# A change to a kernel

A Trainium2 kernel in raw Bass. Each change is traced through the code before it is run; then its result is given, and at the end why.

## The inputs

From the reference program:

~~~python
D_MODEL = 2048
BATCH = 1
SEQ = 256
DEPTH = 2
N_EVEN = (DEPTH + 1) // 2
N_ODD = DEPTH // 2
A_HEAD_DIM = 64
A_HEADS = D_MODEL // 128
A_KV_HEADS = A_HEADS // 8
A_WIDTH = A_HEADS * A_HEAD_DIM
A_KV_WIDTH = A_KV_HEADS * A_HEAD_DIM
WINDOW = 128
A_BLOCK = 128
ROPE_THETA = 10000.0
B_HEAD_DIM = 128
B_HEADS = (D_MODEL // 2) // B_HEAD_DIM
B_WIDTH = B_HEADS * B_HEAD_DIM
B_CHUNK = 16
LB_FLOOR = 1e-30
C_HEAD_DIM = 128
C_HEADS = D_MODEL // C_HEAD_DIM
C_WIDTH = C_HEADS * C_HEAD_DIM
C_BLOCK = 128
EVEN_SPLITS = [A_WIDTH, A_KV_WIDTH, A_KV_WIDTH, A_WIDTH, B_WIDTH, B_WIDTH, B_WIDTH, B_WIDTH]
EVEN_IN = sum(EVEN_SPLITS)
EVEN_MIX = A_WIDTH + B_WIDTH
ODD_IN = 4 * C_WIDTH
EPS = 1e-6
DEPTH_2 = 1
CHUNK = 64
MIX_WIDTH = D_MODEL
SSD_HEAD_DIM = 64
SSD_INNER = MIX_WIDTH // 2
SSD_HEADS = SSD_INNER // SSD_HEAD_DIM
SSD_GROUPS = 2
SSD_STATE = 128
SSD_CONV = 4
SSD_CONV_DIM = SSD_INNER + 2 * SSD_GROUPS * SSD_STATE
FOX_HEAD_DIM = 64
Q_BLOCK = 128
PEER_HEADS = 8
def setup_inputs(seed=0):
    out = dict(first_inputs(seed))
    for name, value in second_inputs(seed + 1).items():
        if name != "x":
            out[name + "_2"] = value
    return out
def setup_inputs(seed=0):
    import zlib
    import numpy as np
    out = dict(_drawn_inputs(seed))
    spreads = {}
    factors = {'q_norm_a': 8.0,
     'k_norm_a': 8.0,
     'sinks_a': 27.459,
     'g_norm_b': 3.469,
     'ln_odd': 2.881,
     'conv_b_2': 2.722,
     'ssd_norm_w_2': 18.788,
     'ln2_w_2': 16.911,
     'lnf_w_2': 7.884,
     'ln1_w_2': 4.268}
    for name, (base, spread) in spreads.items():
        noise = np.random.default_rng([zlib.crc32(name.encode()), seed]).standard_normal(out[name].shape)
        drawn = base * np.exp(spread * noise) if base else spread * noise
        out[name] = __import__('jax').numpy.asarray(drawn.astype(out[name].dtype))
    for name, factor in factors.items():
        out[name] = (out[name] * factor).astype(out[name].dtype)
    return out
~~~

## The kernel

This version passes the check below. Parts that the changes do not touch are left out, as marked.

~~~python
from contextlib import ExitStack
import numpy as np
import concourse.bass as bass
from concourse import mybir
F32 = mybir.dt.float32
F32R = mybir.dt.float32r
U32 = mybir.dt.uint32
BF16 = mybir.dt.bfloat16
ALU = mybir.AluOpType
ACT = mybir.ActivationFunctionType
AX = mybir.AxisListType
P = 128
T = 256
MT = T // P
D = 2048
KT = D // P
NW = 512
# ... lines 18 to 20 left out
A_HEADS, A_KV, A_HD = 16, 2, 64
B_HEADS, B_HD = 8, 128
C_HEADS, C_HD = 16, 128
S_HEADS, S_HD, S_STATE = 16, 64, 128
F_HEADS, F_HD = 16, 64
LEVELS = 7
PE_HEADS, PE_KEYS, PE_TOP = 8, 128, 16
PICKS = PE_HEADS * PE_TOP
# ... lines 29 to 36 left out
V_LN = 0
# ... lines 38 to 43 left out
V_COLS = V_CW + 48
def runs():
    out = []
    base = 0
    for phase, rs in (
# ... lines 49 to 51 left out
        ("even_out", [("w_out_even", 0, 512, 4, "res", 0)]),
        ("odd_in", [("w_in_odd", 0, 512, 4, "scaled", 0), ("w_in_odd", 2048, 512, 4, "chan", 4),
                    ("w_in_odd", 4096, 512, 4, "tok", 8), ("w_in_odd", 6144, 512, 4, "silu", 12)]),
        ("odd_out", [("w_out_odd", 0, 512, 4, "res", 0)]),
        ("two_in", [("w_in_2", 2576, 512, 2, "eighth", 5), ("w_in_2", 5648, 16, 1, "gate", 1),
                    ("w_in_2", 3600, 512, 2, "chan", 7), ("w_in_2", 4624, 512, 2, "tok", 9),
# ... lines 58 to 74 stand in the diff
TWO_TILE = last_tile("odd_out") + 1
ODD_TILE = last_tile("even_out") + 1
# ... lines 77 to 88 left out
def step_at(place, first, every, steps):
    k, r = divmod(place - first, every)
    return k if r == 0 and 0 <= k < steps else None
# ... lines 92 to 111 left out
def two_blocks(nc, a, out):
    ctx = ExitStack()
    with ctx:
        def sb(name, shape, dt=F32):
            return ctx.enter_context(nc.sbuf_tensor(name, shape, dt))
        def sem(name):
            return ctx.enter_context(nc.semaphore(name))
        with ExitStack() as layers:
            def layer_sb(name, shape, dt=F32):
                return layers.enter_context(nc.sbuf_tensor(name, shape, dt))
            HH = layer_sb("HH", [P, KT, T], F32R)
            HL = layer_sb("HL", [P, KT, T], F32R)
            WH = layer_sb("WH", [P, 8, NW], F32R)
            WL = layer_sb("WL", [P, 8, NW], F32R)
            RAW = layer_sb("RAW", [P, 4, 2048])
        UROW = sb("UROW", [P, ROWS_EACH, D])
        VROW = sb("VROW", [P, ROWS_EACH, D])
        XR = sb("XR", [P, MT, D])
        BIG = sb("BIG", [P, 16, 1024])
        WORK = sb("WORK", [P, 4096])
        YB = sb("YB", [P, 2, T])
        ID = sb("ID", [P, P])
        LE = sb("LE", [P, P])
        GT = sb("GT", [P, P])
        ONES = sb("ONES", [P, P])
        NTRI = sb("NTRI", [P, P])
        NONES = sb("NONES", [P, P])
        AMASK = sb("AMASK", [P, 384])
        FMASK = sb("FMASK", [P, 384])
        COLS = sb("COLS", [P, V_COLS])
        ROPE = sb("ROPE", [P, 2, MT, 32])
# ... lines 143 to 154 stand in the diff
            b_vec b_e b_lsg b_kin b_x b_logf b_ml b_lt b_lf b_es b_ex b_qe b_ke b_att b_am b_sum b_cross b_cx b_kx b_lev b_ov
            b_sq b_ss b_rs
            c_mask c_z c_exp c_sp c_e c_min c_w c_pv c_out
            s_dt s_e s_a s_conv s_xbc s_xt s_xd s_cb s_cbm s_ag s_seg s_ex s_l s_y s_yg s_sq s_ss s_lnrs s_rs
            k_in k_t k_c q_s q_sc tk_iota tk_idx tk_e tk_g ln_in
# ... lines 160 to 175 left out
        B_TMP = [YB[:, 0, :], YB[:, 1, :], BIG[:, 2, 256:512], BIG[:, 2, 768:1024]]
# ... lines 177 to 180 left out
        B_EX = [WORK[:, 0:1024], BIG[:, 3, :]]
        B_KE = [WORK[:, 2048:3072], BIG[:, 4, :]]
        S_SQ = [BIG[:, 7, :], BIG[:, 8, :]]
# ... lines 184 to 194 left out
        def chan(tile0, kt):
# ... lines 196 to 199 left out
        DIAG = WORK[:, 3328:3840].rearrange("p (b t) -> p b t", b=4)
        IOTA = WORK[:, 3840:3968]
        GATE = WORK[:, 1024:1280]
        TT = banks[:, 4 * 512:8 * 512]
# ... lines 204 to 209 stand in the diff
            def load_tile(r, i, parity, first):
                t = r["base"] + i
                w = a[r["w"]]
                src = w.rearrange("(k p) n -> p k n", p=P)
                for j in range(4):
                    if r["base"] > 0 or not first:
                        sp.wait_ge(s["wl_done"], 8 * (t - 1) + 2 * (j + 1))
                    dst = RAW[:, j, :].rearrange("p (k n) -> p k n", k=4)[:, :, 0:r["width"]]
                    c = bass.ds(r["c0"] + i * r["width"], r["width"])
                    sp.dma_start(dst, src[:, 4 * j:4 * j + 4, c]).then_inc(s[f"w_full{j}"], 16)
            for m in range(MT):
                sp.dma_start(XR[:, m, :], a["x"][0].rearrange("(m p) d -> p m d", p=P)[:, m, :]).then_inc(s["x_in"], 16)
            for ph in PHASES:
                over_tiles(sp, ph, load_tile)
            sp.wait_ge(s["wl_done"], 8 * N_TILES)
            keys = RAW[:, 0, :].rearrange("p (h f d) -> p h f d", h=PE_HEADS, f=2)
            for f, name in enumerate(("peer_k1_2", "peer_k2_2")):
                sp.dma_start(keys[:, :, f, :], a[name].rearrange("h n d -> n h d")).then_inc(s["k_in"], 16)
            sp.dma_start(LN2, a["ln2_w_2"].partition_broadcast(P)).then_inc(s["ln_in"], 16)
            sp.wait_ge(s["q_sc"], 8)
# ... lines 230 to 236 stand in the diff
        N_CONST = 9
        N_VEC = 12
        @block.gpsimd
        def _(pool):
# ... lines 241 to 266 left out
            pool.sem_inc(s["masks"], 1)
# ... lines 268 to 295 left out
            pool.sem_inc(s["masks"], 1)
# ... lines 297 to 351 left out
            for n in range(N_PICKS + V_LAG):
# ... lines 353 to 362 left out
                if n >= V_LAG:
# ... lines 364 to 367 left out
                    pool.indirect_dma_start(
                        VROW[:, v % ROWS_EACH, :], None, a["peer_v_2"],
                        bass.IndirectOffsetOnAxis(ap=PICK[:, m, pick:pick + 1], axis=0))\
                        .then_inc(s[f"v_row{v % ROWS_EACH}"], 16)
        @block.scalar
        def _(act):
            ch = Chain(act, s["act_chain"])
            link = ch.link
# ... lines 376 to 400 stand in the diff
                w = r["width"]
                for sub in range(8):
                    beside(8 * t + sub)
                    if sub == 4:
                        if not first:
                            leave(r, i - 1, 1 - parity, t - 1)
# ... lines 407 to 410 left out
                    if r["base"] > 0 or not first or sub >= 4:
                        act.wait_ge(s["ws_used"], 8 * t + (sub - 3))
                    raw = RAW[:, sub // 2, :].rearrange("p (k n) -> p k n", k=4)
                    k0 = 2 * (sub % 2)
                    sl = 2 * (sub % 4)
                    act.activation(WH[:, sl:sl + 2, 0:w], raw[:, k0:k0 + 2, 0:w], ACT.Copy)\
                        .then_inc(s["wh_done"], 1)
                if isinstance(i, int) and i == r["n"] - 1:
# ... lines 419 to 442 stand in the diff
                        act.activation(HH[:, kt, :], bank[4 + g % 4][:, kk * T:(kk + 1) * T], ACT.Copy,
                                       scale=COLS[:, V_LN + 16 * n + kt:V_LN + 16 * n + kt + 1])\
                            .then_inc(s["n_h"], 1)
            def y_high(c, kt=None):
                act.wait_ge(s["y_ready"], c + 1)
                act.activation(HH[:, c % 16 if kt is None else kt, :], YB[:, c % 2, :], ACT.Copy).then_inc(s["y_h"], 1)
            def y_high_eight(c, kt, tiles):
                act.wait_ge(s["y_ready"], c + 8)
                act.activation(HH[:, kt:kt + 8, :], tiles.rearrange("p a (b t) -> p (a b) t", t=T), ACT.Copy)\
                    .then_inc(s["y_h"], 8)
            big_scratch = BIG[:, 4:6, :].rearrange("p a b -> p (a b)")
            qT = WORK[:, 0:2048].rearrange("p (k t) -> p k t", k=8)
            kT = WORK[:, 2048:2560].rearrange("p (k t) -> p k t", k=2)
            def a_copy(g):
                act.wait_ge(s["qk_t"], g + 1)
                dst = qT[:, 2 * g:2 * g + 2, :] if g < 4 else kT[:, :, :]
# ... lines 459 to 510 left out
                    act.wait_ge(s["tile_free"], 8 + c)
# ... lines 512 to 527 left out
            def square_chunk(n, j):
                for m in range(MT):
                    act.activation(B_SQUARES, XR[:, m, j * NW:(j + 1) * NW], ACT.Square,
                                   accum_out=SM[:, 132 + 4 * m + j:133 + 4 * m + j]).then_inc(s["n_sq"], 1)
                    act.wait_ge(s["n_sq"], 8 * (n - 1) + 2 * j + m + 1)
# ... lines 533 to 544 left out
            def beside(place):
                if place == B_TURN + 2:
                    log_decays(0)
                i = step_at(place, B_BOUNDS + 1, 2, 2)
                if i is not None:
                    bounds_step(i)
# ... lines 551 to 564 stand in the diff
                if place == A_PREPARE + 4:
                    st = SM[:, 96:132]
                    act.wait_ge(s["aq_ready"], 1)
                    link(act.activation(st, st, ACT.Ln, bias=SM[:, 22:23], scale=1.0 / A_HD))
                    link(act.activation(st, st, ACT.Exp, scale=-0.5))
# ... lines 570 to 587 left out
                g = step_at(place, S_CONV + 5, 4, 3)
                if g is not None:
                    act.wait_ge(s["s_conv"], 4 * (g + 1))
                    act.activation(XBC[:, g * 1024:(g + 1) * 1024], XBC[:, g * 1024:(g + 1) * 1024], ACT.Silu)\
# ... lines 592 to 599 stand in the diff
            act.wait_ge(s["cols_set"], 1)
            norm_high(0)
            phase("even_in")
            def decays(u):
                act.wait_ge(s["b_es"], u + 1)
                if u == 1:
                    act.wait_ge(s["y_l"], 8)
# ... lines 607 to 610 left out
                for b in range(2):
                    ins = act.activation(B_EX[u % 2][:, 512 * b:512 * (b + 1)], bank[b][:, :], ACT.Exp)
                ins.then_inc(s["b_ex"], 1)
# ... lines 614 to 624 left out
            for i in range(2 * B_HEADS + 6):
# ... lines 626 to 631 left out
                if i >= 2 and i % 2 == 0 and i - 2 < 2 * B_HEADS:
# ... lines 633 to 636 left out
                    act.activation(CX, bank[6][:, 0:P], ACT.Copy).then_inc(s["b_cx"], 1)
                if i >= 7 and i % 2 == 1:
                    y_high(8 + (i - 7) // 2)
                if i >= 4 and i % 2 == 0 and i < 2 * B_HEADS + 4:
                    head_square((i - 4) // 2)
# ... lines 642 to 659 stand in the diff
            acol = SM[:, 64:96].rearrange("p (m h) -> p m h", m=2)
            act.wait_ge(s["masks"], 2)
            act.wait_ge(s["s_a"], 1)
            def after(h):
# ... lines 664 to 668 left out
                act.activation(g[:, 256:384], GT[:, :], ACT.Copy, scale=acol[:, 1, h:h + 1]).then_inc(s["s_ag"], 1)
# ... lines 670 to 690 left out
            for g in range(2):
                act.wait_ge(s["s_lnrs"], g + 1)
                act.activation(S_RS[g], S_RS[g], ACT.Exp, scale=-0.5).then_inc(s["s_rs"], 1)
            for g in range(2):
                act.wait_ge(s["y_ready"], 44 + 4 * g)
# ... lines 696 to 704 stand in the diff
                act.wait_ge(s["k_t"], g + 1)
                act.activation(kTp[:, g * 512:(g + 1) * 512], bank[4 + g][:, :], ACT.Copy).then_inc(s["k_c"], 1)
# ... lines 707 to 713 stand in the diff
                    .then_inc(s["tk_g"], 1)
            def square(b):
                act.activation(BIG[:, 8, 0:NW], XR[:, b // 4, (b % 4) * NW:(b % 4 + 1) * NW], ACT.Square,
                               accum_out=SM[:, 132 + b:133 + b]).then_inc(s["n_sq"], 1)
                act.wait_ge(s["n_sq"], 24 + b + 1)
# ... lines 719 to 743 left out
            rms_end(4)
        @block.vector
        def _(dve):
            ch = Chain(dve, s["dve_chain"])
# ... lines 748 to 753 stand in the diff
                for m in range(MT):
                    x = XR[:, m, bass.ds(r["c0"] + i * NW, NW)]
                    ins = dve.tensor_tensor(x, x, bank[2 * parity + m][:, :], ALU.add)
                ins.then_inc(s["tile_free"], 1)
            def split(r, i, parity, first):
                t = r["base"] + i
                w = r["width"]
                for sub in range(8):
# ... lines 762 to 769 left out
                    k0 = 2 * (sub % 2)
                    sl = 2 * (sub % 4)
                    dve.tensor_tensor(WL[:, sl:sl + 2, 0:w], raw[:, k0:k0 + 2, 0:w],
                                      WH[:, sl:sl + 2, 0:w].bitcast(F32), ALU.subtract).then_inc(s["wl_done"], 1)
                if isinstance(i, int) and i == r["n"] - 1:
# ... lines 775 to 796 stand in the diff
                        dve.scalar_tensor_tensor(
# ... lines 798 to 803 stand in the diff
            def y_low(c, kt=None):
                kt = c % 16 if kt is None else kt
                dve.wait_ge(s["y_h"], c + 1)
                dve.tensor_tensor(HL[:, kt, :], YB[:, c % 2, :], HH[:, kt, :].bitcast(F32),
                                  ALU.subtract).then_inc(s["y_l"], 1)
            def y_low_eight(c, kt, tiles):
                dve.wait_ge(s["y_h"], c + 8)
                dve.tensor_tensor(HL[:, kt:kt + 8, :], tiles.rearrange("p a (b t) -> p (a b) t", t=T),
                                  HH[:, kt:kt + 8, :].bitcast(F32), ALU.subtract).then_inc(s["y_l"], 8)
                dve.wait_ge(s["y_l"], c + 8)
# ... lines 814 to 825 left out
                    dve.wait_ge(s["tile_free"], 3)
# ... lines 827 to 977 left out
                dve.wait_ge(s["tile_free"], ODD_TILE + 13 + g)
                dve.wait_ge(s["c_out"], 4 * (g + 1))
                dve.tensor_tensor(BIG[:, g, :], BIG[:, g, :], BIG[:, 12 + g, :], ALU.mult).then_inc(s["y_ready"], 4)
# ... lines 981 to 986 left out
            def convolve(k):
# ... lines 988 to 990 left out
                link(dve.tensor_scalar(y, x, tap(3), COLS[:, V_CB + k:V_CB + k + 1], ALU.mult, ALU.add))
                for back in (1, 2, 3):
                    ins = dve.scalar_tensor_tensor(y[:, back:T], x[:, 0:T - back], tap(3 - back), y[:, back:T],
                                                   ALU.mult, ALU.add)
                    if back < 3:
                        link(ins)
# ... lines 997 to 1002 stand in the diff
                i = step_at(place, B_GATES + 2, 4, 6)
                if i is not None:
                    gates_step(i)
                i = step_at(place, C_FIRST + C_DVE_LAG, 3, C_STEPS)
                if i is not None:
# ... lines 1008 to 1021 left out
                    dve.wait_ge(s["tile_free"], TWO_TILE + 3)
# ... lines 1023 to 1029 left out
                    dve.wait_ge(s["tile_free"], TWO_TILE + 8)
# ... lines 1031 to 1040 left out
                    dve.wait_ge(s["tile_free"], TWO_TILE + 9 + k // 4)
# ... lines 1042 to 1049 left out
            for i in range(1, 2 * B_HEADS + 5):
# ... lines 1051 to 1072 left out
                if i >= 6 and i % 2 == 0:
# ... lines 1074 to 1080 left out
                    link(dve.scalar_tensor_tensor(y, bank[5 + 2 * (h % 2)][:, 0:T], COLS[:, V_GN:V_GN + 1], BRS,
                                                  ALU.mult, ALU.mult))
# ... lines 1083 to 1089 stand in the diff
                dve.wait_ge(s["y_h"], 16 + 4 * (g + 1))
                dve.tensor_tensor(HL[:, 4 * g:4 * g + 4, :], BIG[:, g, :].rearrange("p (b t) -> p b t", t=T),
                                  HH[:, 4 * g:4 * g + 4, :].bitcast(F32), ALU.subtract).then_inc(s["y_l"], 4)
# ... lines 1093 to 1099 stand in the diff
            XD = BIG[:, 14:16, :].rearrange("p a b -> p (a b)").rearrange("p (m h d) -> p m h d", m=2, h=16)
# ... lines 1101 to 1136 left out
            def ssd_low(g):
                dve.wait_ge(s["y_h"], 44 + 4 * g)
                dve.tensor_tensor(HL[:, 4 * g:4 * g + 4, :], BIG[:, g, :].rearrange("p (b t) -> p b t", t=T),
                                  HH[:, 4 * g:4 * g + 4, :].bitcast(F32), ALU.subtract).then_inc(s["y_l"], 4)
            for g in range(2):
                dve.wait_ge(s["s_rs"], g + 1)
                for j in range(4 * g, 4 * g + 4):
                    z = ZS[:, j * T:(j + 1) * T]
                    dve.scalar_tensor_tensor(z, z, COLS[:, V_SSDN + j:V_SSDN + j + 1], S_RS[g],
                                             ALU.mult, ALU.mult).then_inc(s["y_ready"], 1)
# ... lines 1147 to 1153 stand in the diff
            v16 = WORK[:, 0:256].rearrange("p (f k) -> p f k", k=16)
            v4 = WORK[:, 0:256].rearrange("p (h f k) -> p h f k", f=2, k=16)
# ... lines 1156 to 1172 left out
            def top_keys(step):
# ... lines 1174 to 1194 left out
                f, part = (r - 12) // 2, (r - 12) % 2
# ... lines 1196 to 1216 left out
            def add_outputs(m):
                dve.wait_ge(s["v_used"], PICKS * (m + 1))
                for j in range(4):
                    x = XR[:, m, j * NW:(j + 1) * NW]
                    dve.tensor_tensor(x, x, bank[j], ALU.add).then_inc(s["o_add"], 1)
            for step in range(TOP_STEPS):
                top_keys(step)
            dve.wait_ge(s["ln_in"], 16)
# ... lines 1225 to 1230 stand in the diff
                b = n % ROWS_EACH
                dve.wait_ge(s[f"u_row{b}"], 16 * (n // ROWS_EACH + 1))
                if n >= 2:
                    dve.wait_ge(s["u_dot"], n - 1)
                dve.tensor_tensor_reduce(out=JUNK[:, n % 2, :], in0=UROW[:, b, :], in1=TT, op0=ALU.mult, op1=ALU.add, scale=1.0,
# ... lines 1236 to 1252 left out
            for m in range(MT):
                for half in range(2):
                    cs = slice(half * D // 2, (half + 1) * D // 2)
# ... lines 1256 to 1258 left out
        def _(pe):
            def mm(dst, lhsT, rhs, start, stop):
                return pe.matmul(dst, lhsT, rhs, start=start, stop=stop, skip_group_check=True)
            inputs = {"even_in": ("n_l", 0), "even_out": ("y_l", 0), "odd_in": ("n_l", 16), "odd_out": ("y_l", 16),
                      "two_in": ("n_l", 32), "two_out": ("y_l", 40), "peer_q": ("n_l", 48)}
            def tile(r, i, parity, first):
# ... lines 1265 to 1267 left out
                for sub in range(8):
                    beside(8 * t + sub)
                    if sub == 0 and (r["base"] >= 2 or i >= 2):
                        pe.wait_ge(s["tile_free"], t - 1)
# ... lines 1272 to 1275 left out
                    for kk in range(2):
                        kt = 2 * sub + kk
                        sl = 2 * (sub % 4) + kk
                        last = kt == KT - 1
                        if toks:
                            for m in range(MT):
                                ms = slice(m * P, (m + 1) * P)
                                dst = bank[2 * parity + m][:, 0:w]
                                mm(dst, HH[:, kt, ms], WH[:, sl, 0:w], kt == 0, False)
                                mm(dst, HL[:, kt, ms], WH[:, sl, 0:w], False, False)
                                ins = mm(dst, HH[:, kt, ms], WL[:, sl, 0:w], False, last)
                        else:
                            for c in range(4):
                                cs = slice(c * P, (c + 1) * P)
                                dst = bank[2 * parity + c // 2][:, (c % 2) * T:(c % 2 + 1) * T]
                                mm(dst, WH[:, sl, cs], HH[:, kt, :], kt == 0 and c % 2 == 0, False)
# ... lines 1292 to 1313 stand in the diff
            kT = WORK[:, 2048:2560].rearrange("p (k t) -> p k t", k=2)
            lg = WORK[:, 0:768].rearrange("p (b c) -> p b c", b=2)
            def a_turn(g):
                if g == 4:
                    pe.wait_ge(s["qk_c"], 1)
                for kk in range(2):
                    for m in range(MT):
                        if g < 4:
                            pair = 2 * g + kk
                            o = (pair // 4) * 1024 + m * 512 + (pair % 4) * P
                            src = q_t[:, o:o + P]
                        else:
                            src = kd[:, m, kk, :]
                        ins = pe.transpose(bank[4 + g % 4][:, kk * T + m * P:kk * T + (m + 1) * P], src, ID[:, :])
                ins.then_inc(s["qk_t"], 1)
            def attend_step(p, i, score, probs, pt, value, c0):
# ... lines 1330 to 1334 left out
                if 2 <= i <= 17:
# ... lines 1336 to 1339 left out
                    for b in range(3):
                        ins = pe.transpose(bank[6][:, b * P:(b + 1) * P], probs[:, h % 2, b * P:(b + 1) * P],
# ... lines 1342 to 1367 left out
                    pe.wait_ge(s["tile_free"], TWO_TILE + 5)
# ... lines 1369 to 1376 left out
                    pe.wait_ge(s["tile_free"], TWO_TILE + 6 + h // 8)
# ... lines 1378 to 1381 left out
            def stick_step(i):
# ... lines 1383 to 1387 left out
                        pe.wait_ge(s["tile_free"], ODD_TILE + 8)
# ... lines 1389 to 1392 left out
                if 1 <= i <= C_HEADS:
                    h = i - 1
                    ps = bank[4 + h % 2]
# ... lines 1396 to 1398 left out
                    mm(ps[:, P:T], NONES[:, :], sp_[:, T:384], False, True).then_inc(s["c_e"], 1)
                if i >= 3:
                    h = i - 3
                    pe.wait_ge(s["c_w"], h + 1)
                    if h % 4 == 0:
                        pe.wait_ge(s["tile_free"], ODD_TILE + 9 + h // 4)
# ... lines 1405 to 1410 left out
            def log_decays(u):
                h, m = u // 2, u % 2
                if u >= 1:
                    pe.wait_ge(s["b_lf"], u)
# ... lines 1415 to 1420 stand in the diff
                    log_decays(0)
                i = step_at(place, C_FIRST, 3, C_STEPS)
                if i is not None:
                    stick_step(i)
                if place == A_TURN:
                    pe.wait_ge(s["masks"], 2)
# ... lines 1427 to 1434 left out
                i = step_at(place, F_FIRST, 2, ATTEND_STEPS)
                if i is not None:
                    attend_step("f_", i, f_score, F_PROBS, F_PT, f_value, 32)
            pe.wait_ge(s["masks"], 1)
            pe.wait_ge(s["vec_in"], 16 * N_VEC)
# ... lines 1440 to 1446 stand in the diff
            def level_sums(u):
                m = u % 2
# ... lines 1449 to 1455 left out
            def values(u):
                h, m = u // 2, u % 2
                ts = slice(m * P, (m + 1) * P)
                o = bank[5 + 2 * (h % 2)]
                pe.wait_ge(s["b_sum"], u + 1)
                if m == 0 and h >= 2:
                    pe.wait_ge(s["y_ready"], 8 + h - 1)
                v = BIG[:, 9 + h // 4, m * 512 + (h % 4) * P:m * 512 + (h % 4 + 1) * P]
                mm(o[:, ts], v, B_SUM[:, m, :], True, m == 0).then_inc(s["b_lev"], 1)
                if m == 1:
                    pe.wait_ge(s["b_cx"], h + 1)
                    v0 = BIG[:, 9 + h // 4, (h % 4) * P:(h % 4 + 1) * P]
                    mm(o[:, ts], v0, CX, False, True).then_inc(s["b_ov"], 1)
            def products(u):
# ... lines 1470 to 1475 left out
                for l in range(8):
                    dst = bank[2 + l // 4][:, (l % 4) * P:(l % 4 + 1) * P]
                    if l < LEVELS:
                        ins = mm(dst, B_KE[m][:, l * P:(l + 1) * P], qe[:, l, :], True, True)
                    else:
                        ins = mm(dst, chan(7, h)[:, ts], chan(5, h)[:, ts], True, True)
# ... lines 1482 to 1487 left out
            def square_sums(h):
# ... lines 1489 to 1491 left out
                mm(bank[5 + 2 * (h % 2)][:, T:2 * T], ONES[:, :], BSQ, True, True).then_inc(s["b_ss"], 1)
            for i in range(2 * B_HEADS + 4):
# ... lines 1494 to 1499 left out
                if 0 <= i - 2 < 2 * B_HEADS:
                    values(i - 2)
# ... lines 1502 to 1511 stand in the diff
            for g in range(4):
# ... lines 1513 to 1515 left out
                for j in range(4):
                    k = 4 * hh + j
                    ins = pe.transpose(bank[g % 2][:, j * P:(j + 1) * P],
                                       XBC[:, k * T + m * P:k * T + (m + 1) * P], ID[:, :])
                ins.then_inc(s["s_xt"], 1)
# ... lines 1521 to 1528 left out
            def group_sums(g):
                pe.wait_ge(s["s_sq"], g + 1)
                for j in range(4):
                    ins = mm(bank[6 + g][:, 0:T], ONES[:, :], S_SQ[g][:, j * T:(j + 1) * T], j == 0, j == 3)
                ins.then_inc(s["s_ss"], 1)
            for i in range(S_HEADS + 1):
                if i == 14:
                    group_sums(0)
                if i < S_HEADS:
                    h = i
                    g = ag[:, h % 2, :]
                    ps = bank[4 + h % 2]
# ... lines 1541 to 1546 left out
                    mm(ps[:, T:384], g[:, T:384], LE[:, :], False, True).then_inc(s["s_seg"], 1)
                if i >= 1:
# ... lines 1549 to 1553 left out
                    o = bank[j % 2][64 * (h % 2):64 * (h % 2) + 64, :]
                    mm(o[:, 0:T], XD[:, 0, h, :], sL[:, h % 2, 0:T], True, False)
# ... lines 1556 to 1562 stand in the diff
            pe.wait_ge(s["k_in"], 32)
            for g in range(4):
                for j in range(4):
                    ins = pe.transpose(bank[4 + g][:, j * P:(j + 1) * P], keys[:, 4 * g + j, :], ID[:, :])
                ins.then_inc(s["k_t"], 1)
            pe.wait_ge(s["k_c"], 4)
            for g in range(8):
                m = g // 4
                if g >= 4:
                    pe.wait_ge(s["q_sc"], g - 3)
                for j in range(4):
                    f = 4 * (g % 4) + j
                    ins = mm(bank[g % 4][:, j * P:(j + 1) * P], chan(0, f)[:, m * P:(m + 1) * P], kTp[:, f, :],
                             True, True)
                ins.then_inc(s["q_s"], 1)
            for n in range(N_PICKS):
# ... lines 1579 to 1584 left out
                for j in range(4):
                    ins = mm(bank[j], DIAG[:, n % 4, :], VROW[:, b, j * NW:(j + 1) * NW], pick == 0, pick == PICKS - 1)
# ... lines 1587 to 1593 left out
    half = A_HD // 2
# ... lines 1595 to 1612 left out
~~~

## The check

Each version is built for the chip and then run in the instruction-level simulator with its race detector on. The run must end, and the outputs must be finite and agree with the reference within bounds. A version can fail by a data race, a semaphore race, a deadlock, NaN or inf, wrong values, a read of memory that it has not written, or a refusal by the build. The simulator fills memory that was never written with NaN and refuses most reads of bytes that still belong to an earlier tile.

## Change 1, to the kernel above

~~~diff
--- before.py
+++ after.py
@@ -58,17 +58,28 @@
                     ("w_in_2", 2560, 16, 1, "gate", 0), ("w_in_2", 1024, 512, 3, "chan", 2),
                     ("w_in_2", 0, 512, 2, "silu", 0)]),
         ("two_out", [("w_out_2", 0, 512, 4, "res", 0)]),
-        ("peer_q", [("peer_wq_2", 0, 512, 4, "chan", 0)]),
+        ("peer_q", [("peer_wq_2", 0, 512, 4, "plain", 0)]),
     ):
         for w, c0, width, n, kind, dest in rs:
             out.append(dict(phase=phase, w=w, c0=c0, width=width, n=n, kind=kind, dest=dest, base=base))
             base += n
     return out
 RUNS = runs()
+SILU_TILES = {}
+for _r in RUNS:
+    if _r["kind"] == "silu":
+        _r["silu"] = sum(SILU_TILES.values())
+        SILU_TILES[_r["base"]] = _r["n"]
+NORMED = ("even_in", "odd_in", "two_in", "peer_q")
 PHASES = ["even_in", "even_out", "odd_in", "odd_out", "two_in", "two_out", "peer_q"]
 def last_tile(phase):
     return max(r["base"] + r["n"] for r in RUNS if r["phase"] == phase) - 1
+def first_tile(phase):
+    return min(r["base"] for r in RUNS if r["phase"] == phase)
 N_TILES = last_tile("peer_q") + 1
+NORM_AT = [8 * first_tile(phase) for phase in NORMED]
+RS_AT = [NORM_AT[0] + 24, NORM_AT[1] + 8, NORM_AT[2] + 8]
+XT_PARTS = ((0, 2), (2, 4), (4, 8), (8, 12))
 A_PREPARE, A_PREPARE_STEPS = 29, 15
 A_TURN = A_PREPARE + 2 * A_PREPARE_STEPS - 2
 A_FIRST = A_TURN + 3
@@ -143,12 +154,14 @@
         BC = sb("BC", [P, 208])
         SM = sb("SM", [P, 160])
         DTF = sb("DTF", [P, 2, MT, 16])
+        RS = sb("RS", [P, T])
+        RDIAG = sb("RDIAG", [P, MT, P])
         banks = ctx.enter_context(nc.psum_tensor("bank", [P, 8 * 512], F32))
         bank = [banks[:, 512 * i:512 * (i + 1)] for i in range(8)]
         names = """
             const_in vec_in masks vec_t cols_set x_in lnf_in out_done eps_set act_chain dve_chain pool_chain
             w_full0 w_full1 w_full2 w_full3 wh_done wl_done ws_used tile_free
-            n_rstd n_sq n_sum n_x n_t n_h n_l y_ready y_h y_l
+            n_rstd n_sq n_sum n_x n_t n_xt n_h n_l r_diag r_row r_set t_scaled y_ready y_h y_l
             aq_ready qk_t qk_c
             a_score a_soft a_exp a_rcp a_pn a_pt a_ptc a_pv
             f_score f_soft f_exp f_rcp f_pn f_pt f_ptc f_pv f_lg f_lf f_v f_e
@@ -204,6 +217,7 @@
         JUNK = BIG[:, 0:4, :].rearrange("p (m a) b -> p m (a b)", m=2)
         LNF = BIG[:, 4:6, :].rearrange("p a b -> p (a b)")
         LN2 = BIG[:, 6:8, :].rearrange("p a b -> p (a b)")
+        XT = BIG[:, 12:15, :].rearrange("p a (b t) -> p (a b) t", t=T)
         block = ctx.enter_context(nc.Block())
         @block.sync
         def _(sp):
@@ -230,7 +244,7 @@
             sp.dma_start(LNF, a["lnf_w_2"].partition_broadcast(P)).then_inc(s["lnf_in"], 16)
             for part in range(2 * MT):
                 m, half = part // 2, part % 2
-                sp.wait_ge(s["n_x"], 17 + part)
+                sp.wait_ge(s["n_x"], 1 + part)
                 sp.dma_start(out[0].rearrange("(m p) d -> p m d", p=P)[:, m, half * D // 2:(half + 1) * D // 2],
                              BIG[:, part, :]).then_inc(s["out_done"], 16)
             sp.wait_ge(s["out_done"], 16 * 2 * MT)
@@ -376,25 +390,25 @@
             pending = []
             def leave(r, i, parity, t):
                 kind = r["kind"]
+                if kind in ("res", "chan", "scaled", "eighth"):
+                    return
+                if kind == "silu":
+                    act.wait_ge(s["t_scaled"], r["silu"] + i + 1)
+                    x = BIG[:, r["dest"] + i, :]
+                    act.activation(x, x, ACT.Silu).then_inc(s["tile_free"], 1)
+                    return
                 act.wait_ge(s["ws_used"], 8 * (t + 1))
-                if kind == "res":
-                    return
+                if kind != "plain":
+                    act.wait_ge(s["n_rstd"], NORMED.index(r["phase"]) + 1)
                 for b in range(2):
                     ps = bank[2 * parity + b]
+                    rstd = SM[:, 20 + b:21 + b]
                     if kind == "gate":
-                        dst, src = DTF[:, r["dest"], b, :], ps[:, 0:16]
-                    elif kind == "tok" or kind in ("chan", "silu", "scaled", "eighth"):
+                        ins = act.activation(DTF[:, r["dest"], b, :], ps[:, 0:16], ACT.Copy, scale=rstd)
+                    else:
                         w = r["width"]
-                        dst = BIG[:, bass.ds(r["dest"] + i, 1), b * 512:b * 512 + w].rearrange("p o n -> p (o n)")
-                        src = ps[:, 0:w]
-                    if kind == "silu":
-                        ins = act.activation(dst, src, ACT.Silu)
-                    elif kind == "scaled":
-                        ins = act.activation(dst, src, ACT.Copy, scale=float(C_HD) ** -0.5)
-                    elif kind == "eighth":
-                        ins = act.activation(dst, src, ACT.Copy, scale=float(F_HD) ** -0.5)
-                    else:
-                        ins = act.activation(dst, src, ACT.Copy)
+                        ins = act.activation(BIG[:, r["dest"] + i, b * 512:b * 512 + w], ps[:, 0:w], ACT.Copy,
+                                             scale=rstd if kind == "tok" else 1.0)
                 ins.then_inc(s["tile_free"], 1)
             def split(r, i, parity, first):
                 t = r["base"] + i
@@ -419,24 +433,41 @@
                     pending.append((r, i, parity, t))
             def phase(name):
                 over_tiles(act, name, split)
-                leave(*pending.pop())
+                if name.endswith("out"):
+                    pending.pop()
+                else:
+                    leave(*pending.pop())
             def fetch_ln():
                 link(act.activation(SM[:, 144:145], SM[:, 23:24], ACT.Ln))
             def rms(n, scratch):
+                act.wait_ge(s["x_in"], 32)
                 ss = SM[:, 16:18]
                 for m in range(MT):
                     link(act.activation(scratch, XR[:, m, :], ACT.Square, accum_out=ss[:, m:m + 1]))
                 link(act.activation(SM[:, 18:20], ss, ACT.Ln, bias=SM[:, 22:23], scale=1.0 / D))
                 act.activation(SM[:, 20:22], SM[:, 18:20], ACT.Exp, scale=-0.5).then_inc(s["n_rstd"], 1)
-            def rms_rest(n):
-                square_chunk(n, 3)
-                rms_end(n)
             def rms_end(n):
                 act.wait_ge(s["n_sum"], n)
                 link(act.activation(SM[:, 18:20], SM[:, 16:18], ACT.Ln, bias=SM[:, 22:23], scale=1.0 / D))
                 act.activation(SM[:, 20:22], SM[:, 18:20], ACT.Exp, scale=-0.5).then_inc(s["n_rstd"], 1)
-            def norm_high(n):
-                for g in range(8):
+            def xt_out(n, i):
+                for g in (2 * i, 2 * i + 1):
+                    act.wait_ge(s["n_t"], 8 * n + g + 1)
+                    for kk in range(2):
+                        kt = 2 * g + kk
+                        act.activation(XT[:, kt, :], bank[4 + g % 4][:, kk * T:(kk + 1) * T], ACT.Copy,
+                                       scale=COLS[:, V_LN + 16 * n + kt:V_LN + 16 * n + kt + 1])\
+                            .then_inc(s["n_xt"], 1)
+            def norm_parts(n):
+                act.wait_ge(s["ws_used"], NORM_AT[n])
+                act.wait_ge(s["n_xt"], 12 * n)
+                for k0, k1 in XT_PARTS:
+                    act.activation(HH[:, k0:k1, :], XT[:, k0:k1, :], ACT.Copy).then_inc(s["n_h"], k1 - k0)
+                norm_high(n, 6)
+                act.wait_ge(s["tile_free"], NORM_AT[n] // 8)
+                square_chunk(n, 3)
+            def norm_high(n, first=0):
+                for g in range(first, 8):
                     act.wait_ge(s["n_t"], 8 * n + g + 1)
                     for kk in range(2):
                         kt = 2 * g + kk
@@ -551,14 +582,26 @@
                 i = step_at(place, B_GATES, 4, 6)
                 if i is not None:
                     gates_step(i)
+                if place == NORM_AT[0] + 3:
+                    rms(0, big_scratch)
                 for n, phase_ in ((1, "even_out"), (2, "odd_out"), (3, "two_out")):
-                    if place == 8 * last_tile(phase_) + 7:
+                    i = step_at(place, NORM_AT[n] - 17, 8, 3)
+                    if i is not None:
+                        xt_out(n, i)
+                    if place == NORM_AT[n] + 3:
+                        norm_parts(n)
+                    if place == NORM_AT[n] + 4:
                         fetch_ln()
+                        rms_end(n)
                     t0 = last_tile(phase_) - 3
                     j = step_at(place, 8 * (t0 + 1) + 6, 8, 3)
                     if j is not None:
                         act.wait_ge(s["tile_free"], t0 + j + 1)
                         square_chunk(n, j)
+                for n in range(3):
+                    if place == RS_AT[n] + 2:
+                        act.wait_ge(s["r_row"], n + 1)
+                        act.activation(RS[:, :], bank[4][:, 0:T], ACT.Copy).then_inc(s["r_set"], 1)
                 i = step_at(place, C_FIRST + C_ACT_LAG, 3, C_STEPS)
                 if i is not None:
                     stick_step(i)
@@ -592,8 +635,6 @@
                         .then_inc(s["s_xbc"], 1)
             act.wait_ge(s["eps_set"], 1)
             fetch_ln()
-            act.wait_ge(s["x_in"], 32)
-            rms(0, big_scratch)
             act.wait_ge(s["vec_t"], 1)
             act.activation(COLS[:, 0:V_ROWS], bank[0][:, 0:V_ROWS], ACT.Copy)
             act.activation(COLS[:, V_CW:V_COLS], bank[0][:, V_ROWS:V_ROWS + 48], ACT.Copy).then_inc(s["cols_set"], 1)
@@ -642,18 +683,12 @@
                 if i >= 5 and i % 2 == 1 and i < 2 * B_HEADS + 5:
                     head_rms((i - 5) // 2)
             phase("even_out")
-            act.wait_ge(s["tile_free"], last_tile("even_out") + 1)
-            rms_rest(1)
-            norm_high(1)
             phase("odd_in")
             for g in range(4):
                 act.wait_ge(s["y_ready"], 16 + 4 * (g + 1))
                 act.activation(HH[:, 4 * g:4 * g + 4, :], BIG[:, g, :].rearrange("p (b t) -> p b t", t=T), ACT.Copy)\
                     .then_inc(s["y_h"], 4)
             phase("odd_out")
-            act.wait_ge(s["tile_free"], last_tile("odd_out") + 1)
-            rms_rest(2)
-            norm_high(2)
             phase("two_in")
             sE = WORK[:, 768:1536].rearrange("p (b c) -> p b c", b=2)
             ag = WORK[:, 0:768].rearrange("p (b c) -> p b c", b=2)
@@ -696,9 +731,6 @@
                 act.activation(HH[:, 4 * g:4 * g + 4, :], BIG[:, g, :].rearrange("p (b t) -> p b t", t=T), ACT.Copy)\
                     .then_inc(s["y_h"], 4)
             phase("two_out")
-            act.wait_ge(s["tile_free"], last_tile("two_out") + 1)
-            rms_rest(3)
-            norm_high(3)
             phase("peer_q")
             kTp = BIG[:, 4:6, :].rearrange("p a b -> p (a b)")
             for g in range(4):
@@ -707,7 +739,8 @@
             SC = BIG[:, 8:12, :].rearrange("p a b -> p (a b)")
             for g in range(8):
                 act.wait_ge(s["q_s"], g + 1)
-                act.activation(SC[:, g * 512:(g + 1) * 512], bank[g % 4][:, :], ACT.Copy).then_inc(s["q_sc"], 1)
+                act.activation(SC[:, g * 512:(g + 1) * 512], bank[g % 4][:, :], ACT.Copy,
+                               scale=SM[:, 20 + g // 4:21 + g // 4]).then_inc(s["q_sc"], 1)
             def gate_exp(m):
                 act.wait_ge(s["tk_e"], m + 1)
                 act.activation(GATE[:, m * PICKS:(m + 1) * PICKS], GATE[:, m * PICKS:(m + 1) * PICKS], ACT.Exp)\
@@ -748,6 +781,20 @@
             link = ch.link
             pending = []
             def leave(r, i, parity, t):
+                if r["kind"] in ("chan", "silu", "scaled", "eighth"):
+                    dve.wait_ge(s["r_set"], NORMED.index(r["phase"]) + 1)
+                    dve.wait_ge(s["ws_used"], 8 * (t + 1))
+                    rs = RS[:, :].unsqueeze(1).broadcast_to([P, 2, T])
+                    for b in range(2):
+                        dst = BIG[:, r["dest"] + i, b * 512:(b + 1) * 512].rearrange("p (c t) -> p c t", c=2)
+                        ps = bank[2 * parity + b].rearrange("p (c t) -> p c t", c=2)
+                        if r["kind"] in ("chan", "silu"):
+                            ins = dve.tensor_tensor(dst, ps, rs, ALU.mult)
+                        else:
+                            by = float(C_HD if r["kind"] == "scaled" else F_HD) ** -0.5
+                            ins = dve.scalar_tensor_tensor(dst, ps, by, rs, ALU.mult, ALU.mult)
+                    ins.then_inc(s["t_scaled" if r["kind"] == "silu" else "tile_free"], 1)
+                    return
                 if r["kind"] != "res":
                     return
                 dve.wait_ge(s["ws_used"], 8 * (t + 1))
@@ -775,22 +822,15 @@
                     pending.append((r, i, parity, t))
             def phase(name):
                 over_tiles(dve, name, split)
-                leave(*pending.pop())
+                if not name.endswith("out"):
+                    leave(*pending.pop())
             xn = BIG[:, 0:4, :].rearrange("p (m a) b -> p m (a b)", m=2)
             def sum_squares(n):
                 dve.wait_ge(s["n_sq"], 8 * n)
                 dve.tensor_reduce(SM[:, 16:18], SM[:, 132:140].rearrange("p (m j) -> p m j", m=2), AX.X, ALU.add)\
                     .then_inc(s["n_sum"], 1)
-            def norm_low(n):
-                if n >= 1:
-                    sum_squares(n)
-                dve.wait_ge(s["n_rstd"], n + 1)
-                for half in range(2):
-                    cs = slice(half * D // 2, (half + 1) * D // 2)
-                    for m in range(MT):
-                        dve.tensor_scalar(xn[:, m, cs], XR[:, m, cs], SM[:, 20 + m:21 + m], None, ALU.mult)\
-                            .then_inc(s["n_x"], 1)
-                for g in range(8):
+            def norm_low(n, first=0):
+                for g in range(first, 8):
                     dve.wait_ge(s["n_h"], 16 * n + 2 * g + 2)
                     for kk in range(2):
                         kt = 2 * g + kk
@@ -798,6 +838,20 @@
                             HL[:, kt, :], bank[4 + g % 4][:, kk * T:(kk + 1) * T],
                             COLS[:, V_LN + 16 * n + kt:V_LN + 16 * n + kt + 1],
                             HH[:, kt, :].bitcast(F32), ALU.mult, ALU.subtract).then_inc(s["n_l"], 1)
+            def norm_parts(n):
+                for k0, k1 in XT_PARTS:
+                    dve.wait_ge(s["n_h"], 16 * n + k1)
+                    dve.tensor_tensor(HL[:, k0:k1, :], XT[:, k0:k1, :], HH[:, k0:k1, :].bitcast(F32), ALU.subtract)\
+                        .then_inc(s["n_l"], k1 - k0)
+                    if k0 == 0:
+                        leave(*pending.pop())
+                norm_low(n, 6)
+                sum_squares(n)
+            def diagonal(n):
+                dve.wait_ge(s["n_rstd"], n + 1)
+                for m in range(MT):
+                    ins = dve.tensor_scalar(RDIAG[:, m, :], ID[:, :], SM[:, 20 + m:21 + m], None, ALU.mult)
+                ins.then_inc(s["r_diag"], 1)
             def y_wait(c):
                 if c >= 2:
                     dve.wait_ge(s["y_l"], c - 1)
@@ -997,6 +1051,12 @@
                     else:
                         ins.then_inc(s["s_conv"], 1)
             def beside(place):
+                for n in range(1, 4):
+                    if place == NORM_AT[n] + 3:
+                        norm_parts(n)
+                for n in range(3):
+                    if place == NORM_AT[n] + 6:
+                        diagonal(n)
                 i = step_at(place, B_BOUNDS, 2, 3)
                 if i is not None:
                     bounds_step(i)
@@ -1083,7 +1143,6 @@
                     dve.tensor_tensor(y, y, chan(11, h), ALU.mult).then_inc(s["y_ready"], 1)
             y_low(15)
             phase("even_out")
-            norm_low(1)
             phase("odd_in")
             c_gate(3)
             def c_low(g):
@@ -1093,7 +1152,6 @@
             for g in range(4):
                 c_low(g)
             phase("odd_out")
-            norm_low(2)
             phase("two_in")
             dve.wait_ge(s["tile_free"], last_tile("two_in") + 1)
             DT = S_DT
@@ -1147,7 +1205,6 @@
             for g in range(2):
                 ssd_low(g)
             phase("two_out")
-            norm_low(3)
             phase("peer_q")
             dve.wait_ge(s["q_sc"], 8)
             SC = BIG[:, 8:12, :].rearrange("p (m a) b -> p m (a b)", m=2)
@@ -1225,6 +1282,7 @@
             for n in range(N_PICKS):
                 m, pick = n // PICKS, n % PICKS
                 if pick == 0:
+                    dve.wait_ge(s["n_rstd"], 4)
                     if m == 1:
                         dve.wait_ge(s["u_dot"], n)
                     link(dve.scalar_tensor_tensor(TT, XR[:, m, :], SM[:, 20 + m:21 + m], LN2, ALU.mult, ALU.mult))
@@ -1292,22 +1350,22 @@
                                 mm(dst, WH[:, sl, cs], HL[:, kt, :], False, False)
                                 ins = mm(dst, WL[:, sl, cs], HH[:, kt, :], False, last)
                     ins.then_inc(s["ws_used"], 1)
-            xn = BIG[:, 0:4, :].rearrange("p (m a) b -> p m (a b)", m=2)
-            def norm_t(n):
-                for g in range(8):
-                    if g % 4 == 0:
-                        pe.wait_ge(s["n_x"], 4 * n + 2 + g // 2)
-                    if g >= 4:
-                        pe.wait_ge(s["n_l"], 16 * n + 2 * (g - 3))
+            def norm_t(n, groups):
+                for g in groups:
+                    if g >= 4 and n == 0:
+                        pe.wait_ge(s["n_l"], 2 * (g - 3))
+                    elif g >= 4:
+                        pe.wait_ge(s["n_xt"], 12 * (n - 1) + 2 * (g - 3))
                     for kk in range(2):
                         for m in range(MT):
                             c0 = (2 * g + kk) * P
                             ins = pe.transpose(bank[4 + g % 4][:, kk * T + m * P:kk * T + (m + 1) * P],
-                                               xn[:, m, c0:c0 + P], ID[:, :])
+                                               XR[:, m, c0:c0 + P], ID[:, :])
                     ins.then_inc(s["n_t"], 1)
             def phase(name):
                 over_tiles(pe, name, tile)
-                pe.wait_ge(s["tile_free"], last_tile(name) + 1)
+                if not name.endswith("out"):
+                    pe.wait_ge(s["tile_free"], last_tile(name) + 1)
             q_t = BIG[:, 0:2, :].rearrange("p a b -> p (a b)")
             kd = WORK[:, 3584:4096].rearrange("p (m g c) -> p m g c", m=2, g=2)
             qT = WORK[:, 0:2048].rearrange("p (k t) -> p k t", k=8)
@@ -1415,6 +1473,21 @@
                 pe.transpose(bank[4][:, m * P:(m + 1) * P], B_LOGF[:, h * T + m * P:h * T + (m + 1) * P], ID[:, :])\
                     .then_inc(s["b_lt"], 1)
             def beside(place):
+                for n in range(1, 4):
+                    i = step_at(place, NORM_AT[n] - 21, 8, 3)
+                    if i is not None:
+                        pe.wait_ge(s["tile_free"], NORM_AT[n] // 8 - 3 + i)
+                        norm_t(n, (2 * i, 2 * i + 1))
+                    if place == NORM_AT[n] + 1:
+                        pe.wait_ge(s["tile_free"], NORM_AT[n] // 8)
+                        norm_t(n, (6, 7))
+                for n in range(3):
+                    if place == RS_AT[n]:
+                        pe.wait_ge(s["masks"], 2)
+                        pe.wait_ge(s["r_diag"], n + 1)
+                        for m in range(MT):
+                            ins = mm(bank[4][:, m * P:(m + 1) * P], ONES[:, :], RDIAG[:, m, :], True, True)
+                        ins.then_inc(s["r_row"], 1)
                 if place == B_TURN:
                     pe.wait_ge(s["a_soft"], A_HEADS)
                     pe.wait_ge(s["b_logf"], B_HEADS)
@@ -1440,7 +1513,8 @@
             pe.transpose(bank[0][:, 0:V_ROWS], WORK[0:V_ROWS, 0:P], ID[0:V_ROWS, 0:V_ROWS])
             pe.transpose(bank[0][:, V_ROWS:V_ROWS + 48], WORK[0:48, P:2 * P], ID[0:48, 0:48]).then_inc(s["vec_t"], 1)
             pe.wait_ge(s["cols_set"], 1)
-            norm_t(0)
+            pe.wait_ge(s["x_in"], 32)
+            norm_t(0, range(8))
             phase("even_in")
             msf = MS.rearrange("p l i -> p (l i)")
             qe = WORK[:, 1024:2048].rearrange("p (l i) -> p l i", l=8)
@@ -1502,10 +1576,8 @@
                 if i >= 4 and i % 2 == 0:
                     square_sums((i - 4) // 2)
             phase("even_out")
-            norm_t(1)
             phase("odd_in")
             phase("odd_out")
-            norm_t(2)
             phase("two_in")
             XBC = BIG[:, 11:14, :].rearrange("p a b -> p (a b)")
             pe.wait_ge(s["s_xbc"], 3)
@@ -1556,7 +1628,6 @@
                     mm(o[:, P:T], XD[:, 1, h, :], sL[:, h % 2, T:384], False, True).then_inc(s["s_y"], 1)
             group_sums(1)
             phase("two_out")
-            norm_t(3)
             phase("peer_q")
             keys = RAW[:, 0, :].rearrange("p (f d) -> p f d", f=16)
             kTp = BIG[:, 4:6, :].rearrange("p a b -> p (a b)").rearrange("p (f d) -> p f d", f=16)
~~~

### Trace

1. Hunks in order.
- Runs: peer_q kind becomes "plain"; `_r["silu"]` offsets; `NORM_AT`, `RS_AT`, `XT_PARTS`.
- Buffers: `RS` (1 KiB) and `RDIAG` (1 KiB); semaphores `n_xt r_diag r_row r_set t_scaled`; `XT` = BIG tiles 12 to 14.
- SP: `n_x` target 17 becomes 1.
- ACT `leave`: only tok, gate, plain and the second half of silu. ACT norms: `xt_out`, `norm_parts`, `norm_high(n, first)`; rms(0) moves to place 3; RS copy from bank 4; scores scaled by rstd.
- DVE `leave` takes chan, silu, scaled, eighth; `norm_parts`, `diagonal`; xn scaling gone; `n_rstd` 4 before TT.
- PE: transposes XR itself inside the out phases, RS matmul, no tile_free wait after out phases.

2. Algebra. HH+HL now hold x·ln without rstd. The matmul is linear per token, so rstd is applied after: tok and gate use `SM[:, 20 + b:21 + b]` (partition = token), channel layouts use `RS`. `mm(bank[4][:, m*P..], ONES, RDIAG[:, m, :])` gives out[p,t] = rstd[t] on all partitions. peer_q stays unscaled and SC is scaled with index g//4, which is PE's `m = g // 4`. Consistent.

3. Does "plain" keep channel layout on PE? The setting of `toks` is left out (1265 to 1267), so this is not decided by printed lines. The later use `chan(0, f)[:, m*P:...]` needs channel layout.

4. Space. Layers: HH, HL, WH, WL 4×16384 + RAW 32768 = 98304. XR 16384 + BIG 65536 + WORK 16384 + YB 2048 = 100352. Six 512-byte squares 3072, two masks 3072, ROPE 512, BC 832, SM 640, DTF 256, COLS 564. New 2048. Total about 209700, if UROW and VROW fit the layers' room; the Trainium skill gives about 208 KiB = 212992. It fits by about 3 KB.

5. Transposes in out phases. With t0 = NORM/8−4, place NORM−21+8i is tile t0+1+i, sub 3. PE waits `tile_free >= NORM/8-3+i` = t0+1+i, so tile t0+i has been added to XR; groups 2i, 2i+1 cover columns 512i to 512i+511, exactly that chunk. Can PE waiting at sub 3 starve DVE's leave at sub 4? WH/WL subs 0 to 3 of this tile need only the previous tile's `ws_used`, so DVE gets there. Banks: g=4 waits n_xt 12(n−1)+2, which is group 0 copied from bank 4; g=7 waits +8, group 3. ACT `xt_out` runs at sub 7, after PE's sub 3. No cycle.

6. Phase boundary, n=1. PE sub 0 of the new tile needs HL 0:2. ACT at place NORM+3 has issued WH subs 0 to 2 (those need `ws_used` at most NORM−1), waits `ws_used` NORM, writes HH parts, n_h 16n+2, +4, +8, +12. DVE at NORM+3 subtracts part (0,2), giving n_l 16n+2, then `leave(*pending.pop())` adds the last out tile (tile_free NORM/8). PE runs sub 0, then at NORM+1 waits that tile_free and transposes groups 6, 7. ACT `norm_high(n, 6)` then meets n_t 8n+7 and 8n+8, gives n_h 16n+16; DVE norm_low follows. ACT squares chunk 3; DVE sums at n_sq 8n; ACT rms_end at NORM+4. This is live if PE's input wait grows per sub; it sits within the `sub` loop, whose lines 1272 to 1275 are left out. A wait for all 16 at sub 0 would hang, but nothing printed shows one.

7. Is HH or HL overwritten while still read? ACT's `ws_used` NORM covers every old matmul; HL follows n_h. PE writing the new tile into its bank pair before the last out tile leaves: it waits tile_free t−1, and four-tile out phases end on the opposite parity provided the parity alternates. Closed as far as printed.

8. XT lifetime. In even_out, BIG 12 previously held a gate tile (BIG 13 and 14 belong to `even_spare`); DVE's final `y * chan(11, h)` precedes y_ready, which ACT's y_high awaited. In odd_out, BIG 12+g is read before `y_ready` 16+4(g+1). In two_out, XBC and XD are consumed before the last y_ready. XT is read at NORM+3, long before odd_in's silu tile 12 is written. The place of `B_SQUARES` is left out; only an overlap there could hurt.

9. Does tile_free, now incremented by ACT and DVE, race? Within a phase, tile t leaves at sub 4 of tile t+1 on either engine, before that engine's remaining halves of t+1; a phase's last tile leaves earlier. Leaving t+1 waits `ws_used` 8(t+2), which needs wl_done/wh_done of subs 4 to 7 of t+1, issued behind leave(t) on strict FIFO VectorE and ScalarE queues. So increments come in tile order. For silu, ACT waits t_scaled `r["silu"]+i+1`; offsets follow RUNS order, so odd_in's four follow even_in's. The wait at sub 4 needs DVE to have done subs 0 to 3, whose WH is issued. No cycle.

10. RS timing. n=1: rms_end at NORM+4, diagonal at NORM+6, PE at NORM+8, ACT copy at NORM+10, first DVE leave at NORM+12. n=0: rms at 3, diagonal at 6, PE at 24, copy at 26. A leave of tile 2 would run at 28, so channel tiles from 2 on are safe; A_PREPARE at 29 with `tile_free 3` fits tok tiles first. Bank 4: PE has passed n_l 16 by then, so groups 0 and 4 are read. ID reached DVE through masks → PE vec_t → ACT → wh_done. ONES is covered by `masks` 2.

11. A new self-wait on DVE? A DVE beside that waits tile_free for a chan tile at or before sub 4 would now wait for its own later leave. The printed candidate is `TWO_TILE + 9 + k // 4` in the convolution; S_CONV's value is left out, so this stays open. Gate tiles (TWO_TILE+3, +8) are still ACT's. Silu waits in the C gate would need the DVE half too, but tile 12 leaving and its wait are placed by unseen constants as well.

12. Operands. `RS.unsqueeze(1).broadcast_to([P,2,T])` is a step-0 SBUF input beside one PSUM input, within the one-PSUM-input rule of the Trainium skill's page "PSUM — Partial Sum Buffer". Outputs are fp32. ACT scale as [P,1] is allowed. Integer indexing `r["dest"] + i` works since `step_at` already compares integer places.

13. Counts at the end. n_x now only comes from the final stage, four increments, against SP's 1+part. n_sq 24+b and n_sum 4 are unchanged. SM 20:22 for TT: DVE waits n_rstd 4, and rms_end(4) needs DVE's later sum.

14. No printed line gives a fault. The riskiest new access is the boundary overlap of norm_parts with the first tile, closed by `act.wait_ge(s["ws_used"], NORM_AT[n])` and DVE's early `leave(*pending.pop())`. The residue is unseen placement constants and `toks`; a hang from these would be the likeliest failure. The forecast is a pass.

Verdict before the run: it passes the check (chance of passing: 73 in 100).

### Result

The version passed the check.

## Why change 1 passed

A near version failed with a data race:

~~~text
RaceCondition: Single-core race (core 0)
READ(ONES) without proper synchronization with prior op WRITE(ONES) which is Pool instruction #29, but this READ is only synchronized with Pool instructions through #28.
Prior Instruction I-557 :  PL Memset out=[dt.float32@ONES_set:[[128, 128], [1, 128]]] mode=Const constant=1065353216  update:S[pool_chain]++1
Current Instruction I-10080 :  PE Matmult wait:S[r_diag]>=1 out=[dt.float32@bank_set+2048:[[4096, 128], [1, 128]]] in=[dt.float32@RDIAG_set:[[256, 128], [1, 128]], dt.float32@ONES_set:[[128, 128], [1, 128]]] start_tensor_calc=True stop_tensor_calc=True tile_size=(128, 128) tile_position=(0, 0) 
~~~

From that version to this one:

~~~diff
--- before.py
+++ after.py
@@ -79,4 +79,5 @@
 N_TILES = last_tile("peer_q") + 1
 NORM_AT = [8 * first_tile(phase) for phase in NORMED]
+RS_AT = [NORM_AT[0] + 24, NORM_AT[1] + 8, NORM_AT[2] + 8]
 XT_PARTS = ((0, 2), (2, 4), (4, 8), (8, 12))
 A_PREPARE, A_PREPARE_STEPS = 29, 15
@@ -599,5 +600,5 @@
                         square_chunk(n, j)
                 for n in range(3):
-                    if place == NORM_AT[n] + 10:
+                    if place == RS_AT[n] + 2:
                         act.wait_ge(s["r_row"], n + 1)
                         act.activation(RS[:, :], bank[4][:, 0:T], ACT.Copy).then_inc(s["r_set"], 1)
@@ -1482,5 +1483,6 @@
                         norm_t(n, (6, 7))
                 for n in range(3):
-                    if place == NORM_AT[n] + 8:
+                    if place == RS_AT[n]:
+                        pe.wait_ge(s["masks"], 2)
                         pe.wait_ge(s["r_diag"], n + 1)
                         for m in range(MT):
~~~

The easiest place to break is the new read of `ONES` in `even_in`: `mm(bank[4][:, m * P:(m + 1) * P], ONES[:, :], RDIAG[:, m, :], True, True)`. Pool writes `ONES`. `r_diag` comes from DVE, which in `diagonal` builds `RDIAG` from `ID` and `SM` and at n = 0 is itself ordered behind Pool only through the first `masks` increment, so waiting for it does not order that write.

The near version shows this. Its Matmult I-10080 carries `wait:S[r_diag]>=1`, so it is the n = 0 matmul. PE was ordered behind Pool only through #28, and the Memset of `ONES` is #29. Before `phase("even_in")` PE's only wait on `masks` was for 1.

The passing version adds `pe.wait_ge(s["masks"], 2)` before the read. It also moves the n = 0 read from place 8 to `RS_AT[0]` = 24, with ACT's copy at 26. A later place orders nothing by itself, unless PE passes a wait on the way that covers the write. Whether the wait at place 8 would also pass was not run.

Before the change, PE's first printed read of `ONES`, in `square_sums`, came after `even_in` and so after the `masks` 2 wait at `A_TURN`, place 57. The new read comes earlier than that. The deciding rule, that a read must be ordered behind the write, comes from the message.

On a chip. No chip run of this version is shown, and a pass in the simulator leaves that open.

The trace in hindsight. The forecast was right. Step 10 holds the deciding clause, "ONES is covered by `masks` 2", but gives it one line; step 14 names the `norm_parts` boundary as the riskiest access instead. The Pool lines between the two `masks` increments are left out, so that clause was asserted rather than traced.

Steps 3, 6, 7, 8 and 11 leaned on left-out lines: `toks`, PE's input wait, parity, `B_SQUARES`, and the `S_CONV` and C gate places. Under this check the pass settles the doubts about `toks`, the input wait, the self-waits and the step 4 space estimate.

To carry over. When a change moves the first read of a constant tile to an earlier place in an engine's stream, find the wait that orders that engine behind the tile's writer; a wait for the other operand's producer covers it only if that producer was itself ordered behind the writer.
